# A change to a kernel

A Trainium2 kernel in Tile. Each change is traced through the code before it is run; then its result is given, and at the end why.

## The inputs

From the reference program:

~~~python
D_MODEL = 1024
BATCH = 1
SEQ = 512
DEPTH = 2
N_MIXERS = 2
EPS = 1e-6
ATTN_HEADS = 16
ATTN_KV_HEADS = 4
ATTN_HEAD_DIM = D_MODEL // ATTN_HEADS
ATTN_GROUP = ATTN_HEADS // ATTN_KV_HEADS
WINDOW = 128
BLOCK = 128
ROPE_THETA = 500000.0
ROPE_DIM = ATTN_HEAD_DIM // 4
Q_W = ATTN_HEADS * ATTN_HEAD_DIM
KV_W = ATTN_KV_HEADS * ATTN_HEAD_DIM
MEM_LEN = 256
MEM_HEADS = 4
MEM_HEAD_DIM = 128
MEM_W = MEM_HEADS * MEM_HEAD_DIM
LRU_WIDTH = D_MODEL
LRU_BLOCKS = 8
LRU_BLOCK_DIM = LRU_WIDTH // LRU_BLOCKS
LRU_C = 8.0
CONV_WIDTH = 4
CONV_LEFT = (CONV_WIDTH - 1) // 2
ATTN_IN_W = Q_W + 2 * KV_W + MEM_W
LRU_IN_W = 2 * LRU_WIDTH + MEM_W
MIX_OUT_W = Q_W + MEM_W
D_FF = 4 * D_MODEL
NEG = -1e30
kernel_name = "hybrid_window_gqa_rglru_memxattn_encoder"
_drawn_inputs = setup_inputs
def setup_inputs(seed: int = 0) -> dict:
    key = jax.random.key(seed)
    ks = jax.random.split(key, 24)
    n_attn = (DEPTH + N_MIXERS - 1) // N_MIXERS
    n_lru = DEPTH // N_MIXERS
    f32 = jnp.float32
    def nrm(k, shape, scale):
        return jax.random.normal(k, shape, f32) * scale
    u = jax.random.uniform(ks[20], (n_lru, 2, LRU_WIDTH), f32, minval=0.9, maxval=0.999)
    s = u ** (1.0 / LRU_C)
    lam = jnp.log(s) - jnp.log1p(-s)
    positions = (jnp.arange(SEQ, dtype=jnp.int32)[None, :]
                 + jax.random.randint(ks[21], (BATCH, 1), 0, 1024, dtype=jnp.int32))
    return {
        "x": nrm(ks[0], (BATCH, SEQ, D_MODEL), 1.0),
        "mem": nrm(ks[1], (BATCH, MEM_LEN, D_MODEL), 1.0),
        "positions": positions,
        "mix_norm": 1.0 + nrm(ks[2], (DEPTH, D_MODEL), 0.05),
        "mlp_norm": 1.0 + nrm(ks[3], (DEPTH, D_MODEL), 0.05),
        "mem_norm": 1.0 + nrm(ks[4], (D_MODEL,), 0.05),
        "final_norm": 1.0 + nrm(ks[5], (D_MODEL,), 0.05),
        "w_mem_kv": nrm(ks[6], (DEPTH, D_MODEL, 2 * MEM_W), D_MODEL ** -0.5),
        "w_out": nrm(ks[7], (DEPTH, MIX_OUT_W, D_MODEL), MIX_OUT_W ** -0.5),
        "w_up": nrm(ks[8], (DEPTH, D_MODEL, D_FF), D_MODEL ** -0.5),
        "w_down": nrm(ks[9], (DEPTH, D_FF, D_MODEL), D_FF ** -0.5),
        "attn_w_in": nrm(ks[10], (n_attn, D_MODEL, ATTN_IN_W), D_MODEL ** -0.5),
        "attn_sinks": nrm(ks[11], (n_attn, ATTN_HEADS), 0.5),
        "lru_w_in": nrm(ks[12], (n_lru, D_MODEL, LRU_IN_W), D_MODEL ** -0.5),
        "lru_conv_w": nrm(ks[13], (n_lru, CONV_WIDTH, LRU_WIDTH), CONV_WIDTH ** -0.5),
        "lru_conv_b": nrm(ks[14], (n_lru, LRU_WIDTH), 0.02),
        "lru_wa": nrm(ks[15], (n_lru, 2, LRU_BLOCKS, LRU_BLOCK_DIM, LRU_BLOCK_DIM), LRU_BLOCK_DIM ** -0.5),
        "lru_ba": nrm(ks[16], (n_lru, 2, LRU_WIDTH), 0.02),
        "lru_wx": nrm(ks[17], (n_lru, 2, LRU_BLOCKS, LRU_BLOCK_DIM, LRU_BLOCK_DIM), LRU_BLOCK_DIM ** -0.5),
        "lru_bx": nrm(ks[18], (n_lru, 2, LRU_WIDTH), 0.02),
        "lru_lambda": lam,
    }
def setup_inputs(seed=0):
    import zlib
    import numpy as np
    out = dict(_drawn_inputs(seed))
    spreads = {}
    factors = {'mem_norm': 8.0,
     'attn_sinks': 24.929,
     'lru_ba': 64.0,
     'lru_bx': 61.561,
     'lru_conv_b': 3.362}
    for name, (base, spread) in spreads.items():
        noise = np.random.default_rng([zlib.crc32(name.encode()), seed]).standard_normal(out[name].shape)
        drawn = base * np.exp(spread * noise) if base else spread * noise
        out[name] = __import__('jax').numpy.asarray(drawn.astype(out[name].dtype))
    for name, factor in factors.items():
        out[name] = (out[name] * factor).astype(out[name].dtype)
    return out
~~~

## The kernel

This version passes the check below. Parts that the changes do not touch are left out, as marked.

~~~python
from contextlib import ExitStack
import numpy as np
import concourse.bass as bass
import concourse.tile as tile
from concourse import mybir
from concourse._compat import with_exitstack
F32 = mybir.dt.float32
F32R = mybir.dt.float32r
I32 = mybir.dt.int32
AF = mybir.ActivationFunctionType
ALU = mybir.AluOpType
AX = mybir.AxisListType.X
PSUM = bass.MemoryType.PSUM
EPS = 1e-6
NEG = -1e30
S = 512
M = 256
D = 1024
KD = D // 128
NT = S // 128
MAGIC = 12582912.0
TWO_PI = 2.0 * np.pi
PI_BELOW = 3.141592
N_WTS = 208
C_MIX, C_MLP, C_MEM, C_FIN = 0, 16, 32, 40
C_CW, C_CB, C_BA, C_BX, C_LAM = 48, 80, 88, 104, 120
C_FREQ, C_SIGN, C_HPI, C_END = 136, 137, 138, 139
AHEAD_W = 250
AHEAD_E = 300
AHEAD_R = 60
AHEAD_T = 60
RAWS = 10
FIN_AT = 5
PRODUCTS = (1, 6, 7, 5, 3, 2, 4)
def two_pi_parts():
    parts, rest = [], TWO_PI
    for _ in range(3):
        e = np.floor(np.log2(rest)) - 6
        p = np.floor(rest / 2.0 ** e) * 2.0 ** e
        parts.append(float(p))
        rest -= p
    parts.append(float(np.float32(rest)))
    return parts
@with_exitstack
def trunk(ctx: ExitStack, tc, xT_d, memT_d, wts_d, cols_d, ident_d, mask_d, pos_d, sink_d, outT_d, out_d, order):
    nc = tc.nc
    V, A, T = nc.vector, nc.scalar, nc.tensor
    const = ctx.enter_context(tc.tile_pool(name="const", bufs=1))
    wp = ctx.enter_context(tc.tile_pool(name="wp", bufs=3))
    P = nc.gpsimd
    st = ctx.enter_context(tc.tile_pool(name="st", bufs=2))
    ps_m = ctx.enter_context(tc.tile_pool(name="ps_m", bufs=3, space=PSUM))
    ps_a = ctx.enter_context(tc.tile_pool(name="ps_a", bufs=2, space=PSUM))
    cols = const.tile([128, C_END], F32, name="cols")
    ident = const.tile([128, 128], F32, name="ident")
    ones = const.tile([128, 128], F32, name="ones")
    mask = const.tile([128, 384], F32, name="mask")
    sink = const.tile([128, 16], F32, name="sink")
    nsink = const.tile([128, 16], F32, name="nsink")
    m_bc = const.tile([128, M], F32, name="m_bc")
    m_col = const.tile([128, 2], F32, name="m_col")
    xall = const.tile([128, KD, S], F32, name="xT")
    xT = [xall[:, c] for c in range(KD)]
    def ahead(n):
        return tc.high_priority(offset=n)
    def col(i):
        return cols[:, i:i + 1]
    fetched = []
    def load_w(*key):
        if fetched:
            return split_w(*fetched.pop(0), key)
        return split_w(*fetch_w(), key)
    def fetch_w(pool=None):
        raw = (pool or wp).tile([128, 1024], F32, tag="raw", name="raw")
        nc.sync.dma_start(out=raw, in_=wts_d[fetch_n[0]])
        fetch_n[0] += 1
        return (raw,)
    fetch_n = [0]
    def split_w(raw, key):
        order.append(key)
        h = wp.tile([128, 1024], F32R, tag="wh", name="wh")
        l = wp.tile([128, 1024], F32R, tag="wl", name="wl")
        with ahead(AHEAD_W):
            A.copy(out=h, in_=raw)
            V.tensor_tensor(out=l, in0=raw, in1=h.bitcast(F32), op=ALU.subtract)
        return h, l
    def mm3(out, lhsT, rhs, start, stop):
        T.matmul(out, lhsT=lhsT[0], rhs=rhs[0], start=start, stop=False)
        T.matmul(out, lhsT=lhsT[0], rhs=rhs[1], start=False, stop=False)
        T.matmul(out, lhsT=lhsT[1], rhs=rhs[0], start=False, stop=stop)
    def part(pair, *idx):
        return (pair[(slice(None), 0) + idx], pair[(slice(None), 1) + idx])
    def wcol(w, i, n=128):
        return (w[0][:, i * n:(i + 1) * n], w[1][:, i * n:(i + 1) * n])
    def tok(t):
        return slice(t * 128, (t + 1) * 128)
    def mtile(n=S, name="mm"):
        return ps_m.tile([128, n], F32, tag="mm", name=name)
    def split(dst, src):
        A.copy(out=dst[0], in_=src)
        V.tensor_tensor(out=dst[1], in0=src, in1=dst[0].bitcast(F32), op=ALU.subtract)
    def split_scaled(dst, src, g):
        A.activation(out=dst[0], in_=src, func=AF.Copy, scale=g)
        V.scalar_tensor_tensor(out=dst[1], in0=src, scalar=g, in1=dst[0].bitcast(F32),
                               op0=ALU.mult, op1=ALU.subtract)
    def add_square(acc, src, first):
        if first:
            A.activation(out=acc, in_=src, func=AF.Square)
        else:
            sq = st.tile([128, S], F32, tag="sq", name="sq")[:, :src.shape[-1]]
            A.activation(out=sq, in_=src, func=AF.Square)
            V.tensor_tensor(out=acc, in0=acc, in1=sq, op=ALU.add)
    def rstd_of(acc, n, bc, pool=None):
        with ahead(AHEAD_R):
            r = rstd_cols([acc], n)
            nt = n // 128
            dg = (pool or st).tile([128, 4, 128], F32, tag="dg" if pool else "sq", name="dg")
            for t in range(nt):
                V.tensor_scalar(out=dg[:, t, :], in0=ident, scalar1=r[:, t:t + 1], scalar2=None, op0=ALU.mult)
            pb = ps_a.tile([128, S], F32, tag="pv", name="ps_bc", bufs=1)
            T.matmul(pb[:, :n], lhsT=ones, rhs=dg[:, :nt, :].rearrange("p t c -> p (t c)"), start=True, stop=True)
            A.copy(out=bc, in_=pb[:, :n])
        return r
    def rstd_cols(accs, n):
        nt = n // 128
        ps = ps_a.tile([128, S], F32, tag="pv", name="ps_ss", bufs=1)
        for t in range(nt):
            for i, acc in enumerate(accs):
                T.matmul(ps[:, t:t + 1], lhsT=acc[:, tok(t)], rhs=ones[:, 0:1], start=i == 0, stop=i == len(accs) - 1)
        v = st.tile([128, 4], F32, tag="v", name="v")[:, :nt]
        q = st.tile([128, 4], F32, tag="q", name="q")[:, :nt]
        r = st.tile([128, 4], F32, tag="r", name="r")[:, :nt]
        V.tensor_scalar(out=v, in0=ps[:, :nt], scalar1=1.0 / D, scalar2=EPS, op0=ALU.mult, op1=ALU.add)
        A.activation(out=q, in_=v, func=AF.Sqrt)
        V.reciprocal(out=r, in_=q)
        V.scalar_tensor_tensor(out=q, in0=r, scalar=-0.5, in1=r, op0=ALU.mult, op1=ALU.mult)
        V.tensor_tensor(out=q, in0=q, in1=v, op=ALU.mult)
        V.scalar_tensor_tensor(out=r, in0=q, scalar=1.5, in1=r, op0=ALU.add, op1=ALU.mult)
        return r
    def norm_in(pool, gcol):
        h = []
        acc = st.tile([128, S], F32, tag="acc", name="acc", bufs=1)
        for c in range(KD):
            t = pool.tile([128, 2, S], F32R, tag="h", name="h", bufs=KD)
            split_scaled(part(t), xT[c], col(gcol + c))
            add_square(acc, xT[c], c == 0)
            h.append(t)
        bc = st.tile([128, S], F32, tag="bc", name="bc", bufs=1)
        return h, rstd_of(acc, S, bc), bc
    def norm_full(pool, gcol):
        acc = st.tile([128, S], F32, tag="acc", name="acc", bufs=1)
        for c in range(KD):
            add_square(acc, xT[c], c == 0)
        bc = st.tile([128, S], F32, tag="bc", name="bc", bufs=1)
        rstd_of(acc, S, bc)
        h = []
        for c in range(KD):
            x = st.tile([128, S], F32, tag="sq", name="xn")
            V.scalar_tensor_tensor(out=x, in0=xT[c], scalar=col(gcol + c), in1=bc, op0=ALU.mult, op1=ALU.mult)
            t = pool.tile([128, 2, S], F32R, tag="h", name="h", bufs=KD)
            split(part(t), x)
            h.append(t)
        return h
    def proj(w, h, name):
        ps = mtile(S, name)
        for k in range(KD):
            mm3(ps, wcol(w, k), part(h[k]), k == 0, k == KD - 1)
        return ps
    def add_x(c, ps, cut=slice(0, S)):
        with ahead(AHEAD_E):
            V.tensor_tensor(out=xT[c][:, cut], in0=xT[c][:, cut], in1=ps, op=ALU.add)
    def w_out_group(l, row, o):
        for n2 in range(4):
            w = load_w("o", f"w_out{l}", row, n2 * 256)
            for n in range(2):
                ps = mtile(S, "ps_o")
                for k in range(4):
                    mm3(ps, wcol(w, n * 4 + k), part(o[k]), k == 0, k == 3)
                add_x(n2 * 2 + n, ps)
    def load_mem(pool, bufs=KD):
        raws, hs = [], []
        for c in range(KD):
            raw = pool.tile([128, M], F32, tag="mraw", name="mraw", bufs=bufs)
            nc.sync.dma_start(out=raw, in_=memT_d[c])
            raws.append(raw)
        for c in range(KD):
            t = pool.tile([128, 2, M], F32R, tag="memH", name="memH", bufs=KD)
            split_scaled(part(t), raws[c], col(C_MEM + c))
            hs.append(t)
        return raws, hs
    def mkv_tiles(pool):
        return ([pool.tile([128, 2, M], F32R, tag="mkh", name="mkh", bufs=4) for _ in range(4)],
                [pool.tile([128, 2, S], F32R, tag="mvh", name="mvh", bufs=2) for _ in range(2)])
    def mem_kv(l, pool, memH, mkh, mvh, stats=None, after_load=lambda: None):
        for i in range(4):
            w = load_w("s", f"w_mem{l}", i * 128)
            after_load()
            ps = ps_a.tile([128, M], F32, tag=("sc", "pt")[i % 2], name="ps_mk")
            for k in range(KD):
                mm3(ps, wcol(w, k), part(memH[k]), k == 0, k == KD - 1)
            if i == 0 and stats:
                stats()
            t = pool.tile([128, M], F32, tag="mkf", name="mkf", bufs=2)
            with ahead(AHEAD_E):
                V.tensor_tensor(out=t, in0=ps, in1=m_bc, op=ALU.mult)
            split(part(mkh[i]), t)
        for i in range(2):
            ps = [mtile(256, "ps_mv") for _ in range(2)]
            for half in range(2):
                w = load_w("m", f"w_mem{l}", half * 512, 512 + i * 256)
                after_load()
                for t in range(2):
                    for k in range(4):
                        mm3(ps[t], part(memH[half * 4 + k], tok(t)), wcol(w, k, 256), half == 0 and k == 0,
                            half == 1 and k == 3)
            for t in range(2):
                with ahead(AHEAD_E):
                    split_scaled(part(mvh[t], slice(i * 256, (i + 1) * 256)), ps[t], m_col[:, t:t + 1])
    def mem_attn(pool, w_in, col0, mkh, mvh, h, bc, o, bufs=2):
        for hd in range(4):
            ps = proj(load_w("s", w_in, col0 + hd * 128), h, "ps_mq")
            q = pool.tile([128, 2, S], F32R, tag="mq", name="mq", bufs=2)
            if bc is None:
                split_scaled(part(q), ps, 128.0 ** -0.5)
            else:
                qf = pool.tile([128, S], F32, tag="mqf", name="mqf", bufs=2)
                V.scalar_tensor_tensor(out=qf, in0=ps, scalar=128.0 ** -0.5, in1=bc, op0=ALU.mult, op1=ALU.mult)
                split(part(q), qf)
            p = pool.tile([128, NT, M], F32, tag="mp", name="mp", bufs=2)
            nm = pool.tile([128, NT], F32, tag="mnm", name="mnm", bufs=2)
            sm = pool.tile([128, NT], F32, tag="msm", name="msm", bufs=2)
            for g in range(2):
                sc = ps_a.tile([128, 2, M], F32, tag="sc", name="sc")
                for t2 in range(2):
                    mm3(sc[:, t2, :], part(q, tok(g * 2 + t2)), part(mkh[hd]), True, True)
                V.tensor_reduce(out=nm[:, g * 2:g * 2 + 2], in_=sc, axis=AX, op=ALU.max, negate=True)
                for t2 in range(2):
                    t = g * 2 + t2
                    A.activation(out=p[:, t, :], in_=sc[:, t2, :], func=AF.Exp, bias=nm[:, t:t + 1], scale=1.0,
                                 accum_out=sm[:, t:t + 1])
            V.reciprocal(out=sm, in_=sm)
            for t in range(NT):
                A.activation(out=p[:, t, :], in_=p[:, t, :], func=AF.Copy, scale=sm[:, t:t + 1])
            op = ps_a.tile([128, S], F32, tag="pv", name="pv", bufs=1)
            for m in range(2):
                pt = ps_a.tile([128, S], F32, tag="pt", name="pt")
                for t in range(NT):
                    T.transpose(pt[:, tok(t)], p[:, t, tok(m)], ident)
                ptr = pool.tile([128, 2, S], F32R, tag="mpt", name="mpt", bufs=2)
                split(part(ptr), pt)
                mm3(op, part(mvh[m], tok(hd)), part(ptr), m == 0, m == 1)
            split(part(o[hd]), op)
    class Quad:
        def __init__(self, pool, mat, k0, n0, first=False):
            self.a, self.pool, self.first = {}, pool, first
            self.key = ("q", mat, k0, n0)
        def raw(self, i, j):
            if (i, j) not in self.a:
                t = fetch_w(None if self.first or (i, j) == (0, 1) else self.pool)[0]
                order.append(self.key + (i, j))
                self.a[i, j] = t
            return self.a[i, j]
        def operand(self, i):
            a = self.raw
            if i == 1:
                a(0, 0), a(1, 0), a(1, 1)
                op = split_raw(a(0, 0))
                with ahead(AHEAD_W):
                    P.tensor_tensor(out=a(0, 0), in0=a(0, 0), in1=a(1, 0), op=ALU.add)
                    self.n = self.pool.tile([128, 1024], F32, tag="raw", name="wsum")
                    P.tensor_tensor(out=self.n, in0=a(0, 0), in1=a(1, 1), op=ALU.add)
            elif i == 6:
                op = split_raw(self.n)
                a(0, 1)
                with ahead(AHEAD_W):
                    P.tensor_tensor(out=a(1, 0), in0=a(1, 0), in1=a(1, 1), op=ALU.add)
            elif i == 7:
                op = split_raw(a(0, 0))
            elif i == 5:
                op = split_raw(a(1, 0))
                with ahead(AHEAD_W):
                    P.tensor_tensor(out=self.n, in0=self.n, in1=a(0, 1), op=ALU.add)
            else:
                op = split_raw({3: self.n, 2: a(0, 1), 4: a(1, 1)}[i])
            return op
    def split_raw(raw):
        h = wp.tile([128, 1024], F32R, tag="wh", name="wh")
        l = wp.tile([128, 1024], F32R, tag="wl", name="wl")
        with ahead(AHEAD_W):
            A.copy(out=h, in_=raw)
            V.tensor_tensor(out=l, in0=raw, in1=h.bitcast(F32), op=ALU.subtract)
        return h, l
    def blocks_of(pool):
        return {n: pool.tile([128, 4, 256], F32, tag=f"b{n}", name=f"b{n}", bufs=1) for n in (11, 12, 21, 22, 0)}
    def activations(pool, tag, b, bufs):
        def factor(i, fine=False):
            t = pool.tile([128, 2, 4, 256], F32R, tag=tag, name=tag, bufs=bufs)
            src = b[{1: 11, 6: 0, 7: 12, 5: 11, 3: 22, 2: 21, 4: 0}[i]]
            with ahead(AHEAD_T):
                if i == 4:
                    V.tensor_tensor(out=b[0], in0=b[0], in1=b[21], op=ALU.subtract)
                for k in (((0, 2), (2, 4)) if i == 1 else ((0, 4),)):
                    k = slice(*k)
                    h, l, x = t[:, 0, k], t[:, 1, k], src[:, k]
                    if i == 6:
                        A.activation(out=h, in_=x, func=AF.Copy, scale=-1.0)
                        V.scalar_tensor_tensor(out=l, in0=x, scalar=-1.0, in1=h.bitcast(F32), op0=ALU.mult,
                                               op1=ALU.subtract)
                    else:
                        split((h, l), x)
                if i == 1:
                    V.tensor_tensor(out=b[11], in0=b[11], in1=b[12], op=ALU.subtract)
                    V.tensor_tensor(out=b[0], in0=b[22], in1=b[11], op=ALU.add)
                    V.tensor_tensor(out=b[12], in0=b[22], in1=b[12], op=ALU.subtract)
            return t
        return factor
    def seven(quads, factor, taken):
        x, y, z = {}, {}, {}
        for i in PRODUCTS:
            t = factor(i)
            for q, w in enumerate(quads):
                wh, wl = w.operand(i)
                if i in (1, 2, 7):
                    {1: x, 2: y, 7: z}[i][q] = seven_bank()
                bank = (x if i in (1, 6, 5, 3) else y if i == 2 else z)[q]
                for p in range(2):
                    out = bank[:, p * 256:(p + 1) * 256]
                    for k in range(4):
                        c = slice((p * 4 + k) * 128, (p * 4 + k + 1) * 128)
                        first, last = i in (1, 2, 7) and p == 0 and k == 0, p == 1 and k == 3
                        T.matmul(out, lhsT=wh[:, c], rhs=t[:, 0, k], start=first, stop=False,
                                 skip_group_check=True)
                        T.matmul(out, lhsT=wh[:, c], rhs=t[:, 1, k], start=False, stop=False,
                                 skip_group_check=True)
                        T.matmul(out, lhsT=wl[:, c], rhs=t[:, 0, k], start=False, stop=last,
                                 skip_group_check=True)
                with ahead(AHEAD_E):
                    taken(q, i, bank.rearrange("p (a t) -> p a t", a=2))
    n_bank = [0]
    def seven_bank():
        n_bank[0] += 1
        if n_bank[0] % 5 < 3:
            return mtile(S, "ps_7")
        return ps_a.tile([128, S], F32, tag=("sc", "pt")[n_bank[0] % 2], name="ps_7")
    HALVES = (slice(0, 256), slice(256, 512))
    def mlp(l, extra=None):
        hpm = tc.tile_pool(name=f"hm{l}", bufs=7, side="right")
        hm = hpm.__enter__()
        with tc.tile_pool(name=f"raws{l}", bufs=RAWS) as rp, tc.tile_pool(name=f"mlp{l}", bufs=2) as up:
            b = blocks_of(up)
            acc = st.tile([128, S], F32, tag="acc", name="acc", bufs=1)
            for c in range(KD):
                for t in range(2):
                    A.activation(out=b[(11, 12, 21, 22)[c % 2 * 2 + t]][:, c // 2], in_=xT[c][:, HALVES[t]],
                                 func=AF.Copy, scale=col(C_MLP + 8 * l + c))
                add_square(acc, xT[c], c == 0)
            bc = st.tile([128, S], F32, tag="bc", name="bc", bufs=1)
            make = activations(hm, "h7", b, 7)
            h = {}
            def h_of(i):
                if i not in h:
                    h[i] = make(i)
                    if i == 1:
                        rstd_of(acc, S, bc)
                return h[i]
            def emit_up(g):
                if g == 0:
                    for i in PRODUCTS:
                        h_of(i)
                b.update(blocks_of(up))
                def taken(q, i, bank):
                    k = slice(q * 2, q * 2 + 2)
                    if i in (1, 6):
                        A.copy(out=b[{1: 11, 6: 21}[i]][:, k], in_=bank)
                    elif i == 5:
                        A.copy(out=b[22][:, k], in_=bank)
                        finish(22, k, zs[q], True)
                    elif i == 7:
                        zs[q] = bank
                    else:
                        finish({3: 12, 2: 11, 4: 21}[i], k, bank, i != 3)
                def finish(n, k, bank, more):
                    u = b[n][:, k]
                    if more:
                        V.tensor_tensor(out=u, in0=bank, in1=u, op=ALU.add)
                        bank = u
                    half = bc[:, HALVES[n % 10 - 1]].rearrange("p (o t) -> p o t", o=1).to_broadcast([128, 2, 256])
                    V.scalar_tensor_tensor(out=u, in0=bank, scalar=0.0, in1=half,
                                           op0=ALU.max if n < 20 else ALU.min, op1=ALU.mult)
                    A.activation(out=u, in_=u, func=AF.Square)
                zs = {}
                seven([Quad(rp, f"w_up{l}", 0, g * 8 + q * 4, g + q == 0) for q in range(2)], h_of, taken)
            def emit_down(g):
                def taken(q, i, bank):
                    if i == 7:
                        zs[q] = bank
                    for n in {1: (11,), 6: (21,), 7: (), 5: (22, 220), 3: (12,), 2: (11,), 4: (21,)}[i]:
                        src = bank
                        if n == 220:
                            n, src = 22, zs[q]
                        i0 = q * 4 + n // 10 - 1
                        dst = xall[:, i0:i0 + 3:2, HALVES[n % 10 - 1]]
                        V.tensor_tensor(out=dst, in0=dst, in1=src, op=ALU.add if n < 20 else ALU.subtract)
                zs = {}
                seven([Quad(rp, f"w_down{l}", g * 1024, q * 4) for q in range(2)],
                      activations(up, "u7", b, 2), taken)
            def emit_last():
                with tc.tile_pool(name="last", bufs=4, side="right") as lp:
                    u = {}
                    for n in (11, 21, 12, 22):
                        u[n] = lp.tile([128, 2, 4, 256], F32R, tag="ul", name="ul")
                        for k in range(2):
                            k = slice(2 * k, 2 * k + 2)
                            split((u[n][:, 0, k], u[n][:, 1, k]), b[n][:, k])
                    def down(w, half):
                        ps = mtile(256, "ps_d")
                        for k in range(KD):
                            mm3(ps, wcol(w, k), part(u[(11, 21)[k % 2] + half], k // 2), k == 0, k == KD - 1)
                        return ps
                    acc = st.tile([128, S], F32, tag="acc", name="acc", bufs=1)
                    for c in range(5):
                        w = load_w("s", f"w_down{l}", c * 128, 3 * 1024)
                        for half in range(2):
                            add_x(c, down(w, half), HALVES[half])
                        add_square(acc, xT[c], c == 0)
                    w = [load_w("s", f"w_down{l}", c * 128, 3 * 1024) for c in (5, 6, 7)]
                    for half in range(2):
                        cut = HALVES[half]
                        for c in (5, 6, 7):
                            add_x(c, down(w[c - 5], half), cut)
                            if half == 0 or c < 7:
                                add_square(acc[:, cut], xT[c][:, cut], False)
                        if half == 0:
                            final_first(acc, lp)
                    final_rest(acc, lp)
            for g in range(4):
                emit_up(g)
# ... lines 438 to 441 left out
                if g == 3 and l == 1:
                    emit_last()
                else:
                    emit_down(g)
    def final_first(acc, pool):
        cut = slice(0, 256)
        bc = pool.tile([128, 256], F32, tag="bcf", name="bcf")
        rstd_of(acc[:, cut], 256, bc, pool)
        for c in range(KD):
            V.scalar_tensor_tensor(out=xT[c][:, cut], in0=xT[c][:, cut], scalar=col(C_FIN + c), in1=bc,
                                   op0=ALU.mult, op1=ALU.mult)
            nc.sync.dma_start(out=outT_d[c], in_=xT[c][:, cut])
    def final_rest(acc, pool):
        cut = slice(256, S)
        sq = pool.tile([128, 256], F32, tag="bcf", name="sq7")
        A.activation(out=sq, in_=xT[7][:, cut], func=AF.Square)
        turned = [ps_a.tile([128, S], F32, tag=t, name="ps_out") for t in ("sc", "pt", "sc", "pt")]
        r = None
        for c in range(KD):
            A.activation(out=xT[c][:, cut], in_=xT[c][:, cut], func=AF.Copy, scale=col(C_FIN + c))
            if c == FIN_AT:
                r = rstd_cols([acc[:, cut], sq], 256)
            for t in range(2):
                T.transpose(turned[t * 2 + c // 4][:, tok(c % 4)], xT[c][:, tok(2 + t)], ident)
        for i in range(4):
            t, d = i // 2, i % 2
            o = pool.tile([128, S], F32, tag="fo", name="fo", bufs=4)
            if d == 0:
                A.activation(out=o, in_=turned[i], func=AF.Copy, scale=r[:, t:t + 1])
            else:
                V.tensor_scalar(out=o, in0=turned[i], scalar1=r[:, t:t + 1], scalar2=None, op0=ALU.mult)
            (nc.scalar if d == 0 else nc.sync).dma_start(out=out_d[tok(t), d * S:(d + 1) * S], in_=o)
    nc.gpsimd.memset(ones, 1.0)
    warm = const.tile([128, 1], F32, name="warm")
    A.activation(out=warm, in_=ones[:, 0:1], func=AF.Sqrt)
    nc.sync.dma_start(out=cols, in_=cols_d)
    nc.scalar.dma_start(out=ident, in_=ident_d)
    h_pool = tc.tile_pool(name="hp0", bufs=KD)
    hp = h_pool.__enter__()
    rope_pool = tc.tile_pool(name="ropet", bufs=2)
    rpt = rope_pool.__enter__()
    mkv_pool = tc.tile_pool(name="mkv0", bufs=1)
    kv0 = mkv_pool.__enter__()
    at_a = tc.tile_pool(name="at_a", bufs=1, side="right")
    ap = at_a.__enter__()
    mkh, mvh = mkv_tiles(kv0)
    with tc.tile_pool(name="memp", bufs=1) as mp:
        fetched.append(fetch_w())
        raws, memH = load_mem(mp)
        fetched.extend([fetch_w(), fetch_w()])
        x_left = list(range(KD))
        def load_x():
            if x_left:
                c = x_left.pop(0)
                nc.sync.dma_start(out=xT[c], in_=xT_d[c])
        def mem_stats():
            macc = mp.tile([128, M], F32, tag="macc", name="macc")
            for c in range(KD):
                add_square(macc, raws[c], c == 0)
            V.tensor_copy(out=m_col, in_=rstd_of(macc, M, m_bc))
        mem_kv(0, mp, memH, mkh, mvh, mem_stats, load_x)
    h, rcol, bc = norm_in(hp, C_MIX)
    om = ap.tile([128, 4, 2, S], F32R, tag="om", name="om")
    o_mem = [om[:, j] for j in range(4)]
    ma_pool = tc.tile_pool(name="ma0", bufs=2)
    mem_attn(ma_pool.__enter__(), "attn_in", 1536, mkh, mvh, h, bc, o_mem)
    nc.scalar.dma_start(out=mask, in_=mask_d)
    nc.scalar.dma_start(out=sink, in_=sink_d.partition_broadcast(128))
    V.tensor_scalar(out=nsink, in0=sink, scalar1=-1.0, scalar2=None, op0=ALU.mult)
    ck = rpt.tile([128, S], F32, name="ck", bufs=1)
    sk = rpt.tile([128, S], F32, name="sk", bufs=1)
    with tc.tile_pool(name="rope", bufs=1) as rp:
        posi = rp.tile([128, S], I32, name="posi")
        nc.sync.dma_start(out=posi, in_=pos_d.partition_broadcast(128))
        ang = rp.tile([128, S], F32, name="ang")
        kk = rp.tile([128, S], F32, name="kk")
        V.tensor_copy(out=ang, in_=posi)
        V.tensor_scalar(out=ang, in0=ang, scalar1=col(C_FREQ), scalar2=None, op0=ALU.mult)
        for unit in (4096.0, 1.0):
            V.tensor_scalar(out=kk, in0=ang, scalar1=1.0 / (TWO_PI * unit), scalar2=MAGIC, op0=ALU.mult, op1=ALU.add)
            V.tensor_scalar(out=kk, in0=kk, scalar1=-MAGIC, scalar2=None, op0=ALU.add)
            for p in two_pi_parts():
                V.scalar_tensor_tensor(out=ang, in0=kk, scalar=-p * unit, in1=ang, op0=ALU.mult, op1=ALU.add)
        V.tensor_scalar(out=ang, in0=ang, scalar1=PI_BELOW, scalar2=-PI_BELOW, op0=ALU.min, op1=ALU.max)
        A.activation(out=sk, in_=ang, func=AF.Sin)
        A.activation(out=ck, in_=ang, func=AF.Abs)
        A.activation(out=ck, in_=ck, func=AF.Sin, scale=-1.0, bias=col(C_HPI))
    V.scalar_tensor_tensor(out=sk, in0=sk, scalar=col(C_SIGN), in1=bc, op0=ALU.mult, op1=ALU.mult)
    V.tensor_tensor(out=ck, in0=ck, in1=bc, op=ALU.mult)
    HALF = (slice(0, 64), slice(64, 128))
    swap = [i ^ 8 for i in range(32)]
    ka, vv, qq = {}, {}, {}
    for g in range(2):
        for ab in range(2):
            ka[g, ab] = ap.tile([128, 2, S], F32R, tag="k", name="k", bufs=4)
    for t in range(NT):
        vv[t] = ap.tile([128, 2, 2, 192], F32R, tag="v", name="v", bufs=NT)
        nc.gpsimd.memset(vv[t][:, :, :, 64:128].bitcast(F32), 0.0)
    def rope(ps):
        t = rpt.tile([128, S], F32, tag="rt", name="rt")
        sh = rpt.tile([128, S], F32, tag="rs", name="rs")
        with ahead(AHEAD_E):
            V.tensor_tensor(out=t, in0=ps, in1=ck, op=ALU.mult)
            V.stream_shuffle(out=sh, in_=ps, mask=swap)
        V.tensor_tensor(out=sh, in0=sh, in1=sk, op=ALU.mult)
        V.tensor_tensor(out=t, in0=t, in1=sh, op=ALU.add)
        return t
    for g in range(2):
        t = rope(proj(load_w("s", "attn_in", 1024 + g * 128), h, "ps_k"))
        for ab in range(2):
            k, s = ka[g, ab], HALF[ab]
            for to in HALF:
                A.copy(out=k[to, 0], in_=t[s])
            for to in HALF:
                V.tensor_tensor(out=k[to, 1], in0=t[s], in1=k[s, 0].bitcast(F32), op=ALU.subtract)
    wv = [load_w("m", "attn_in", half * 512, 1280) for half in range(2)]
    for t in range(NT):
        ps = mtile(256, "ps_v")
        for k in range(KD):
            mm3(ps, part(h[k], tok(t)), wcol(wv[k // 4], k % 4, 256), k == 0, k == KD - 1)
        src = ps.rearrange("p (g a e) -> p g a e", g=2, a=2)
        for g in range(2):
            dst = [vv[t][:, i, g, :].rearrange("p (a e) -> p a e", a=3)[:, 0:3:2, :] for i in range(2)]
            with ahead(AHEAD_E):
                split_scaled(dst, src[:, g], rcol[:, t:t + 1])
    ma_pool.__exit__(None, None, None)
    mkv_pool.__exit__(None, None, None)
    at_b = tc.tile_pool(name="at_b", bufs=1, side="right")
    qp = at_b.__enter__()
    for g in range(2):
        for j in range(4):
            t = rope(proj(load_w("s", "attn_in", (g * 4 + j) * 128), h, "ps_q"))
            qq[g, j] = qp.tile([128, 2, S], F32R, tag="q", name="q", bufs=8)
            for ab in range(2):
                s, q = HALF[ab], qq[g, j][:, ab]
                A.copy(out=q[s], in_=t[s])
                V.tensor_tensor(out=q[HALF[1 - ab]], in0=t[s], in1=q[s].bitcast(F32), op=ALU.subtract)
    rope_pool.__exit__(None, None, None)
    h_pool.__exit__(None, None, None)
    def win_attn(g, pool, o):
        for n in range(NT):
            k0, k1 = max(0, n - 1), min(NT, n + 2)
            nk = (k1 - k0) * 128
            m0 = (k0 - n + 1) * 128
            op = ps_a.tile([128, S], F32, tag="pv", name="pv", bufs=1)
            for ab in range(2):
                p = pool.tile([128, 4, 384], F32, tag="p", name="p", bufs=3)
                nm = pool.tile([128, 4], F32, tag="nm", name="nm", bufs=3)
                sm = pool.tile([128, 4], F32, tag="sm", name="sm", bufs=3)
                dn = pool.tile([128, 4], F32, tag="dn", name="dn", bufs=3)
                c0 = g * 8 + ab * 4
                for j in range(4):
                    sc = ps_a.tile([128, S], F32, tag="sc", name="sc")[:, :nk]
# ... lines 595 to 597 left out
                    V.tensor_tensor_reduce(out=p[:, j, :nk], in0=sc, in1=mask[:, m0:m0 + nk],
                                           scale=-0.125, scalar=nsink[:, c0 + j:c0 + j + 1], op0=ALU.add, op1=ALU.min,
                                           accum_out=nm[:, j:j + 1])
                    A.activation(out=p[:, j, :nk], in_=p[:, j, :nk], func=AF.Exp, bias=nm[:, j:j + 1], scale=-1.0,
                                 accum_out=sm[:, j:j + 1])
                V.tensor_tensor(out=dn, in0=sink[:, c0:c0 + 4], in1=nm, op=ALU.add)
                A.activation(out=dn, in_=dn, func=AF.Exp)
                V.tensor_tensor(out=sm, in0=sm, in1=dn, op=ALU.add)
                V.reciprocal(out=sm, in_=sm)
                for j in range(4):
                    if ab:
                        A.activation(out=p[:, j, :nk], in_=p[:, j, :nk], func=AF.Copy, scale=sm[:, j:j + 1])
                    else:
                        V.tensor_scalar(out=p[:, j, :nk], in0=p[:, j, :nk], scalar1=sm[:, j:j + 1], scalar2=None,
                                        op0=ALU.mult)
                for kb in range(k0, k1):
                    pt = ps_a.tile([128, S], F32, tag="pt", name="pt")
                    for j in range(4):
                        T.transpose(pt[:, tok(j)], p[:, j, tok(kb - k0)], ident)
                    ptr = pool.tile([128, 2, S], F32R, tag="ptr", name="ptr", bufs=3)
# ... lines 618 to 622 left out
    at_c = tc.tile_pool(name="at_c", bufs=1, side="right")
    cp = at_c.__enter__()
    with tc.tile_pool(name="wa", bufs=2) as wa:
        o = [None, None]
        o[0] = cp.tile([128, 4, 2, S], F32R, name="o0")
        win_attn(0, wa, o[0])
        o[1] = cp.tile([128, 4, 2, S], F32R, name="o1")
# ... lines 630 to 636 left out
    mkv_pool = tc.tile_pool(name="mkv1", bufs=1, side="right")
    mem_pool = tc.tile_pool(name="memp1", bufs=1, side="right")
    mem1 = []
    def memory1():
        kv1 = mkv_pool.__enter__()
        mp = mem_pool.__enter__()
        mem1.extend([mkv_tiles(kv1), mp, load_mem(mp, 4)[1]])
    mlp(0, memory1)
    (mkh, mvh), mp, memH = mem1
    h_pool = tc.tile_pool(name="hp1", bufs=KD)
    hp = h_pool.__enter__()
    lo = tc.tile_pool(name="lo", bufs=KD)
# ... lines 649 to 652 left out
    o_mem = [lop.tile([128, 2, S], F32R, tag="o", name="om") for _ in range(4)]
    with tc.tile_pool(name="mem1", bufs=1) as m1:
        mem_attn(m1, "lru_in", 2048, mkh, mvh, h, None, o_mem)
    mkv_pool.__exit__(None, None, None)
    lr = tc.tile_pool(name="lr", bufs=2)
    lp = lr.__enter__()
    lam = cols[:, C_LAM:C_LAM + 16]
    sp4, sp8, ta, tb, te = [lp.tile([128, 16], F32, name=n, bufs=1) for n in ("sp4", "sp8", "ta", "tb", "te")]
    V.tensor_scalar(out=ta, in0=lam, scalar1=-1.0, scalar2=None, op0=ALU.mult)
    V.tensor_tensor(out=tb, in0=lam, in1=ta, op=ALU.min)
    A.activation(out=te, in_=tb, func=AF.Exp)
    V.tensor_scalar(out=tb, in0=te, scalar1=2.0, scalar2=None, op0=ALU.add)
    V.reciprocal(out=tb, in_=tb)
    V.tensor_tensor(out=te, in0=te, in1=tb, op=ALU.mult)
    V.tensor_tensor(out=tb, in0=te, in1=te, op=ALU.mult)
    V.memset(sp4, 1.0 / 19)
    for i in range(8, -1, -1):
        V.tensor_tensor(out=sp4, in0=sp4, in1=tb, op=ALU.mult)
        V.tensor_scalar(out=sp4, in0=sp4, scalar1=1.0 / (2 * i + 1), scalar2=None, op0=ALU.add)
    V.tensor_tensor(out=sp4, in0=sp4, in1=te, op=ALU.mult)
    V.tensor_scalar(out=sp4, in0=sp4, scalar1=2.0, scalar2=None, op0=ALU.mult)
    V.tensor_scalar(out=ta, in0=ta, scalar1=0.0, scalar2=None, op0=ALU.max)
    V.tensor_tensor(out=ta, in0=ta, in1=sp4, op=ALU.add)
    V.tensor_scalar(out=sp4, in0=ta, scalar1=4.0, scalar2=None, op0=ALU.mult)
    V.tensor_scalar(out=sp8, in0=ta, scalar1=-8.0, scalar2=None, op0=ALU.mult)
    rt, it, tt, xcs, xhs, hs, o_l = {}, {}, {}, {}, {}, {}, {}
    def xb_pair(c2):
        for c in (c2, c2 + 1):
            ps = proj(load_w("s", "lru_in", c * 128), h, "ps_xb")
            xc = xcs[c] = lp.tile([128, S], F32, tag="xc", name="xc", bufs=4)
# ... lines 683 to 689 left out
            xhs[c] = lp.tile([128, 2, S], F32R, tag="xh", name="xh", bufs=4)
            split(part(xhs[c]), xc)
    def lru_pair(c2):
        cs = (c2, c2 + 1)
        wg = load_w("g", c2)
        for e, c in enumerate(cs):
            rt[c] = lp.tile([128, 2, S], F32, tag="rt", name="rt", bufs=3)
            it[c] = lp.tile([128, 2, S], F32, tag="it", name="it", bufs=3)
            tt[c] = lp.tile([128, 2, S], F32, tag="tt", name="tt", bufs=3)
            for d in range(2):
                for b, (dst, bias) in enumerate(((rt[c], C_BA), (it[c], C_BX))):
                    pg = ps_a.tile([128, S], F32, tag=("sc", "pt")[b], name="ps_g")
# ... lines 702 to 713 left out
        for c in cs:
# ... lines 715 to 724 left out
            hs[c] = lp.tile([128, S], F32, tag="hs", name="hs", bufs=4)
            V.tensor_tensor(out=hs[c], in0=rt[c][:, 0, :], in1=rt[c][:, 1, :], op=ALU.add)
    def gate_pair(c2):
        for c in (c2, c2 + 1):
            ps = proj(load_w("s", "lru_in", 1024 + c * 128), h, "ps_gt")
            gl = lp.tile([128, S], F32, tag="gl", name="gl")
            A.activation(out=gl, in_=ps, func=AF.Gelu_apprx_tanh)
            V.tensor_tensor(out=gl, in0=gl, in1=hs[c], op=ALU.mult)
            o_l[c] = lop.tile([128, 2, S], F32R, tag="o", name="ol")
            split(part(o_l[c]), gl)
# ... lines 735 to 766 left out
def pack_cols(mix_norm, mlp_norm, mem_norm, final_norm, conv_w, conv_b, ba, bx, lam):
    freq, sign, half_pi = np.zeros((3, 128), np.float32)
    inv = (500000.0 ** (-2.0 * np.arange(8) / 16)).astype(np.float32)
    half_pi[:] = np.pi / 2
    for p in range(128):
        if p % 64 < 16:
            freq[p] = inv[p % 8]
            sign[p] = -1.0 if p % 64 < 8 else 1.0
    rows = [a.reshape(-1, 128) for a in (mix_norm, mlp_norm, mem_norm, final_norm, conv_w, conv_b, ba, bx, lam)]
    return np.ascontiguousarray(np.concatenate(rows + [freq[None], sign[None], half_pi[None]], 0).T)
def kernel(x, mem, positions, mix_norm, mlp_norm, mem_norm, final_norm, w_mem_kv, w_out, w_up, w_down, attn_w_in,
# ... lines 778 to 804 left out
    args = [nc.dram_tensor(n, a.shape, mybir.dt.from_np(a.dtype), kind="ExternalInput").ap() for n, a in arrays.items()]
    outs = [nc.dram_tensor(n, sh, F32, kind="ExternalOutput").ap()
# ... lines 807 to 813 left out
    first, rest = r.results[0]["outT"], r.results[0]["out"]
    return np.concatenate([first.reshape(1024, 256).T, rest], 0)[None]
~~~

## The check

Each version is built for the chip and then run in the instruction-level simulator with its race detector on. The run must end, and the outputs must be finite and agree with the reference within bounds. A version can fail by a data race, a semaphore race, a deadlock, NaN or inf, wrong values, a read of memory that it has not written, or a refusal by the build. The simulator fills memory that was never written with NaN and refuses most reads of bytes that still belong to an earlier tile. Tile gives a tile its slot at its first write; tiles of one tag take their slots in the order in which the code first writes them, while other ready work may be reordered; a deadlock over slots is found when the kernel is built. The race detector takes semaphore waits and drains, with what follows from them, as order. Queue order serves between TensorE's matmuls and transposes, except in the row-tile case below; on another engine it does not order a compute instruction's write after an earlier compute instruction's read, whatever the distance. It also counts as data races, when nothing orders them, two engines on one PSUM bank and 32-partition quadrant, reads included; two matmuls from different row tiles of one tiling mode into one bank and quadrant; and two Pool instructions in which different Q7 cores both read or both write the same 16 partitions, the cores being counted from each operand's start partition. A wait on an engine's compute instruction covers its earlier compute instructions. Most reads of SBUF or PSUM bytes last written under another tensor's name are refused, padding included.

## Change 1, to the kernel above

~~~diff
--- before.py
+++ after.py
@@ -29,7 +29,7 @@
 AHEAD_E = 300
 AHEAD_R = 60
 AHEAD_T = 60
-RAWS = 10
+RAWS = 9
 FIN_AT = 5
 PRODUCTS = (1, 6, 7, 5, 3, 2, 4)
 def two_pi_parts():
@@ -46,7 +46,7 @@
     nc = tc.nc
     V, A, T = nc.vector, nc.scalar, nc.tensor
     const = ctx.enter_context(tc.tile_pool(name="const", bufs=1))
-    wp = ctx.enter_context(tc.tile_pool(name="wp", bufs=3))
+    wp = ctx.enter_context(tc.tile_pool(name="wp", bufs=4))
     P = nc.gpsimd
     st = ctx.enter_context(tc.tile_pool(name="st", bufs=2))
     ps_m = ctx.enter_context(tc.tile_pool(name="ps_m", bufs=3, space=PSUM))
@@ -71,7 +71,7 @@
             return split_w(*fetched.pop(0), key)
         return split_w(*fetch_w(), key)
     def fetch_w(pool=None):
-        raw = (pool or wp).tile([128, 1024], F32, tag="raw", name="raw")
+        raw = (pool or wp).tile([128, 1024], F32, tag="raw", name="raw", bufs=RAWS if pool else 2)
         nc.sync.dma_start(out=raw, in_=wts_d[fetch_n[0]])
         fetch_n[0] += 1
         return (raw,)
@@ -256,42 +256,43 @@
             self.key = ("q", mat, k0, n0)
         def raw(self, i, j):
             if (i, j) not in self.a:
-                t = fetch_w(None if self.first or (i, j) == (0, 1) else self.pool)[0]
+                t = fetch_w(None if (j == 0 if self.first else (i, j) == (0, 1)) else self.pool)[0]
                 order.append(self.key + (i, j))
                 self.a[i, j] = t
             return self.a[i, j]
         def operand(self, i):
             a = self.raw
-            if i == 1:
-                a(0, 0), a(1, 0), a(1, 1)
-                op = split_raw(a(0, 0))
-                with ahead(AHEAD_W):
-                    P.tensor_tensor(out=a(0, 0), in0=a(0, 0), in1=a(1, 0), op=ALU.add)
+            with ahead(AHEAD_W):
+                if i == 1:
+                    a(0, 0), a(1, 0), a(1, 1)
+                    op = split_raw(a(0, 0))
+                    V.tensor_tensor(out=a(0, 0), in0=a(0, 0), in1=a(1, 0), op=ALU.add)
                     self.n = self.pool.tile([128, 1024], F32, tag="raw", name="wsum")
-                    P.tensor_tensor(out=self.n, in0=a(0, 0), in1=a(1, 1), op=ALU.add)
-            elif i == 6:
-                op = split_raw(self.n)
-                a(0, 1)
-                with ahead(AHEAD_W):
-                    P.tensor_tensor(out=a(1, 0), in0=a(1, 0), in1=a(1, 1), op=ALU.add)
-            elif i == 7:
-                op = split_raw(a(0, 0))
-            elif i == 5:
-                op = split_raw(a(1, 0))
-                with ahead(AHEAD_W):
-                    P.tensor_tensor(out=self.n, in0=self.n, in1=a(0, 1), op=ALU.add)
-            else:
-                op = split_raw({3: self.n, 2: a(0, 1), 4: a(1, 1)}[i])
+                    V.tensor_tensor(out=self.n, in0=a(0, 0), in1=a(1, 1), op=ALU.add)
+                elif i == 6:
+                    op = split_raw(self.n)
+                    a(0, 1)
+                elif i == 7:
+                    op = split_raw(a(0, 0))
+                    V.tensor_tensor(out=a(1, 0), in0=a(1, 0), in1=a(1, 1), op=ALU.add)
+                elif i == 5:
+                    op = split_raw(a(1, 0))
+                    V.tensor_tensor(out=self.n, in0=self.n, in1=a(0, 1), op=ALU.add)
+                else:
+                    op = split_raw({3: self.n, 2: a(0, 1), 4: a(1, 1)}[i])
             return op
     def split_raw(raw):
         h = wp.tile([128, 1024], F32R, tag="wh", name="wh")
         l = wp.tile([128, 1024], F32R, tag="wl", name="wl")
-        with ahead(AHEAD_W):
-            A.copy(out=h, in_=raw)
-            V.tensor_tensor(out=l, in0=raw, in1=h.bitcast(F32), op=ALU.subtract)
+        A.copy(out=h, in_=raw)
+        V.tensor_tensor(out=l, in0=raw, in1=h.bitcast(F32), op=ALU.subtract)
         return h, l
     def blocks_of(pool):
-        return {n: pool.tile([128, 4, 256], F32, tag=f"b{n}", name=f"b{n}", bufs=1) for n in (11, 12, 21, 22, 0)}
+        b = {0: pool.tile([128, 4, 256], F32, tag="b0", name="b0", bufs=1)}
+        for j in (1, 2):
+            b[j] = pool.tile([128, 2, 4, 256], F32, tag=f"b{j}", name=f"b{j}", bufs=1)
+            b[j * 10 + 1], b[j * 10 + 2] = b[j][:, 0], b[j][:, 1]
+        return b
     def activations(pool, tag, b, bufs):
         def factor(i, fine=False):
             t = pool.tile([128, 2, 4, 256], F32R, tag=tag, name=tag, bufs=bufs)
@@ -350,18 +351,18 @@
             b = blocks_of(up)
             acc = st.tile([128, S], F32, tag="acc", name="acc", bufs=1)
             for c in range(KD):
-                for t in range(2):
-                    A.activation(out=b[(11, 12, 21, 22)[c % 2 * 2 + t]][:, c // 2], in_=xT[c][:, HALVES[t]],
-                                 func=AF.Copy, scale=col(C_MLP + 8 * l + c))
                 add_square(acc, xT[c], c == 0)
             bc = st.tile([128, S], F32, tag="bc", name="bc", bufs=1)
+            rstd_of(acc, S, bc)
+            for c in range(KD):
+                two = [a.rearrange("p (t s) -> p t s", t=2) for a in (xT[c], bc)]
+                V.scalar_tensor_tensor(out=b[c % 2 + 1][:, :, c // 2], in0=two[0], scalar=col(C_MLP + 8 * l + c),
+                                       in1=two[1], op0=ALU.mult, op1=ALU.mult)
             make = activations(hm, "h7", b, 7)
             h = {}
             def h_of(i):
                 if i not in h:
                     h[i] = make(i)
-                    if i == 1:
-                        rstd_of(acc, S, bc)
                 return h[i]
             def emit_up(g):
                 if g == 0:
@@ -384,9 +385,7 @@
                     if more:
                         V.tensor_tensor(out=u, in0=bank, in1=u, op=ALU.add)
                         bank = u
-                    half = bc[:, HALVES[n % 10 - 1]].rearrange("p (o t) -> p o t", o=1).to_broadcast([128, 2, 256])
-                    V.scalar_tensor_tensor(out=u, in0=bank, scalar=0.0, in1=half,
-                                           op0=ALU.max if n < 20 else ALU.min, op1=ALU.mult)
+                    A.activation(out=u, in_=bank, func=AF.Relu, scale=1.0 if n < 20 else -1.0)
                     A.activation(out=u, in_=u, func=AF.Square)
                 zs = {}
                 seven([Quad(rp, f"w_up{l}", 0, g * 8 + q * 4, g + q == 0) for q in range(2)], h_of, taken)
@@ -488,7 +487,7 @@
     with tc.tile_pool(name="memp", bufs=1) as mp:
         fetched.append(fetch_w())
         raws, memH = load_mem(mp)
-        fetched.extend([fetch_w(), fetch_w()])
+        fetched.append(fetch_w())
         x_left = list(range(KD))
         def load_x():
             if x_left:
~~~

### Trace

1. Hunks in order.
 - `RAWS` goes 10 to 9, the slots of tag `raw` in the MLP pool `rp`.
 - `wp` default goes 3 to 4: tags `wh`, `wl`.
 - `fetch_w`: `bufs=RAWS if pool else 2`, so `wp`'s `raw` has 2 slots.
 - `Quad.raw`: the first quad takes (0,0),(1,0) from `wp` and column 1 from `rp`.
 - `operand`: adds go from Pool to Vector, the `a(1,0)` sum moves from product 6 to 7, and all of it, fetches included, sits in `ahead(AHEAD_W)`.
 - `split_raw` loses its own `ahead`.
 - `blocks_of`: tags b1, b2 of `[128, 2, 4, 256]` replace b11..b22.
 - `mlp`: `rstd_of` runs first and x is normalised going into b; `finish` uses Relu.
 - `fetched` holds two tiles, not three.

2. Do two `bufs` values meet under one tag? In `rp`, `fetch_w` gives 9, and `wsum` takes the pool default, `bufs=RAWS`, 9. In `wp`, every `raw` comes through `fetch_w` with 2. They agree.

3. Start-up: `fetched.append(fetch_w())`, then `load_mem`, then one more: two tiles on two slots. The first `load_w` pops tile 0, the second tile 1, the third fetches `wts_d[2]` after slot 0's split. `order.append(key)` still follows fetch order, so weights and keys stay matched.

4. Do the raw slots deadlock in an ordinary `seven`? Product 1 takes (0,0),(1,0),(1,1),n for q=0 and the same for q=1: 8 of 9. Product 6 takes two (0,1) tiles from `wp`: 2 of 2. The last reads are (0,0) at 7, (1,0) at 5, n at 3, (0,1) at 2, (1,1) at 4. The next `seven` needs slots only after these in program order. No cycle.

5. The first `seven` (g=0): `wp` gives q0's (0,0) and (1,0); `rp` gives q0's (1,1), n, then q1's four, then q0's (0,1): 7 of 9. At product 6, q1's (0,1) is a third `wp` tile, while q0's (0,0) lives until product 7 and (1,0) until 5. Can its DMA wait for ever? Its slot needs `op = split_raw(a(0, 0))` of q0 at 7. That reads q0's (0,0), written long before, and takes `wh`/`wl` slots that the matmuls of products 1 and 6 free. Those read `n` and `t`, not q1's (0,1). The first reader of q1's (0,1) is `self.n ... a(0, 1)` at 5, after 7. The wait ends. The old code had such waits too, but the dependence list above is what closes it.

6. Sums by hand. Product 1: split 00; 00 becomes 00+10; n = 00+10+11. Product 6: split n. Product 7: split 00 (=00+10), then 10 becomes 10+11. Product 5: split 10 (=10+11), n gains 01. Product 3: split n. Products 2 and 4: plain 01 and 11. Product 6 reads only `n`, so the later `a(1,0)` add changes nothing. The in-place Vector write of `a(0,0)` follows the Vector subtract and the Activation copy that read it; these are tracked tile accesses, which Tile guards by semaphore. Both Vector inputs start at partition 0, so the two-input quadrant hazard the Trainium skill describes for VectorE does not arise.

7. Blocks: formerly `(11, 12, 21, 22)[c % 2 * 2 + t]` at `[:, c // 2]`. Now `b[c % 2 + 1][:, :, c // 2]`, with `b[1][:, 0]` named 11. c=0 gives 11,12 at k=0; c=3 gives 21,22 at k=1; c=7 gives 21,22 at k=3. Same placement. Output and inputs are `[128, 2, 256]`; the output steps 1024 elements within one partition row. Keys 1 and 2 are read nowhere else.

8. Does the merged b1 with `bufs=1` block itself? In `emit_up(g)`, the new b1 is first written at product 1 (11). Old 11 and 12 are read last in `factor`: at g=0 all seven are built before `b.update`; for g>0 in `emit_down(g-1)`, emitted before. New b1: 11 is filled by q=0 (k 0,1) and q=1 (k 2,3), 12 at product 3, and none is read earlier. b2 likewise: 21 at 6, 22 at 5. Unwritten reads are excluded.

9. Values: the old u was max(bank,0)·rstd, squared. Now x·gain·rstd enters the products, linear in x, and `Relu` with scale 1 or -1 is squared. For n>20, min(bank,0)² equals relu(-bank)². rstd is applied once, since `half` is gone. `rstd_of(acc, S, bc)` writes all of `bc` before the loop reads it. ScalarE may read PSUM (product 3) and write SBUF; the other calls are in place over one view.

10. Space: `wp` is +4096 bytes outside the MLP; inside, RAWS gives 4096 back. Base in bytes: const 20736, wp 10×4096 = 40960, st 8384, together 70080.
 - Attention with the `rope` pool open: hp0 32768, ropet 12288, mkv0 16384, at_a 45056, ma0 28800, rope 6144: total 211520. Against about 208 KiB it leaves about 1,300.
 - Window attention: 70080 + at_a 45056 + at_b 32768 + at_c 32768 + wa 31008 = 211680, leaving about 1,200, with lines 618 to 622 left out.
 - `memp` phase: 204224.
 - MLP: 70080 + 57344 + 36864 + 36864 = 201152, as before.

11. LRU: 70080 + hp1 32768 + lo 32768 + printed `lr` tiles (320 + 8192 + 16384 + 36864 + 8192 + 4096 = 74048) = 209664, leaving about 3,200. Parts of `xb_pair` and `lru_pair` are left out, so this total cannot be closed; nothing printed exceeds the limit.

12. `wh`/`wl`: `emit_last` holds three weight pairs in four slots; `wv` holds two. The fetches under `ahead` raise priority only: within a tag the first-write order stays, and data dependences bind. The PSUM tags of `rstd_of` and `seven_bank` are unaltered; moving `rstd_of` before the factors only puts its `pv` and `dg` tiles earlier, with `dg` following the `sq` tiles already consumed.

13. Weighing: no certain fault was found. The nearest danger is space, with about 1,200 bytes left in window attention and unseen tiles in the LRU part. Second is the third `wp` raw in the first `seven`, closed by `op = split_raw(a(0, 0))` at product 7, which needs nothing from it. The riskiest new access is the strided write of `b[c % 2 + 1][:, :, c // 2]`, closed by `b[j * 10 + 1], b[j * 10 + 2] = b[j][:, 0], b[j][:, 1]`. The version is expected to pass; a refusal for space would be the likeliest failure.

Verdict before the run: it passes the check (chance of passing: 87 in 100).

### Result

The version passed the check.

## Why change 1 passed

A near version deadlocked:

~~~text
DeadlockException: Deadlock detected!
Tile raw_3000 (needed by I-3001, InstDMACopy from kernel.py::75) is waiting for a slot of tag 'raw' (without tag= or offset=, a tile's tag is its name) of pool 'wp' (bufs=2); all of that tag's slots are held by raw_2996, raw_2998.
If the tiles on a line above must be live at the same time, raise bufs= for their tag or give some of them another tag.
  line 808, in kernel: with tile.TileContext(nc) as tc:
~~~

From that version to this one:

~~~diff
--- before.py
+++ after.py
@@ -257,5 +257,5 @@
         def raw(self, i, j):
             if (i, j) not in self.a:
-                t = fetch_w(None if self.first or (i, j) == (0, 1) else self.pool)[0]
+                t = fetch_w(None if (j == 0 if self.first else (i, j) == (0, 1)) else self.pool)[0]
                 order.append(self.key + (i, j))
                 self.a[i, j] = t
~~~

The deciding rule, which the message shows at work, is that a slot comes free only after the last access to its tile. In `operand(1)` of the first quad, `V.tensor_tensor(out=self.n, in0=a(0, 0), in1=a(1, 1), op=ALU.add)` reads (0,0) and needs (1,1). (1,0) likewise stays live for `V.tensor_tensor(out=a(1, 0), in0=a(1, 0), in1=a(1, 1), op=ALU.add)`. Three raw tiles must therefore live together, while `bufs=RAWS if pool else 2` gives `wp` two slots.

The near version took the whole first quad from `wp` through `None if self.first or ...`. Its message shows raw_3000 waiting on slots held by raw_2996 and raw_2998. These are likely (1,1), (0,0) and (1,0), since no other printed fetch group needs three `wp` tiles at once.

`j == 0 if self.first` sends (1,1) to `rp`, so the adds can run. The third `wp` tile is then the second quad's (0,1), and its wait ends once `split_raw(a(0, 0))` of product 7 has read the first quad's (0,0). Nothing before that read needs the waiting tile. The kernel before the change kept all four in `wp`, but there `wp` had `bufs=3`, enough for the three live together.

On a chip. No chip run of this version is shown, and a pass in the simulator leaves that open.

The trace in hindsight. Step 5 decided it: it placed (1,1) in `rp`, followed the third `wp` tile, and closed the wait with the split at product 7. The near version's run confirms that this was the place to look. One clause of step 5 is wrong, though its conclusion holds: the matmuls of products 1 and 6 do not read `n` itself but the split pairs, taken from (0,0) at product 1 and from `n` at product 6. The totals recount: 70080, 211520, 211680, 201152, 209664 bytes, and 7 of 9 slots. Steps 10 and 11 rested partly on left-out lines; the pass settles that the build found space there. Step 5 did not spell out why three live tiles in two slots would be a cycle.

To carry over. When a change cuts a tag's slots or moves tiles between pools, count the tiles of that tag that one instruction chain needs live together, and check that the last access of at least one held tile does not need the tile still waiting for a slot.
